# A change to a kernel

A Trainium2 kernel in raw Bass. Each change is traced through the code before it is run; then its result is given, and at the end why.

## The inputs

From the reference program:

~~~python
D_MODEL = 1024
BATCH = 1
SEQ = 256
DEPTH = 2
DEC_BATCH = 8
DEC_SEQ = 1
PAST_LEN = 2048
PAGE_SIZE = 128
N_LAYERS_A = (DEPTH + 1) // 2
N_LAYERS_B = DEPTH // 2
DN_HEADS = 8
DN_DK = 128
DN_DV = 128
DN_QK_W = DN_HEADS * DN_DK
DN_V_W = DN_HEADS * DN_DV
CONV_WIDTH = 4
CONV_CH = 2 * DN_QK_W + DN_V_W
CHUNK = 64
POOL_WINDOWS = (2, 4, 8, 16)
POOL_GROUPS = len(POOL_WINDOWS)
POOL_W = D_MODEL
POOL_GW = POOL_W // POOL_GROUPS
POOL_BUF = max(POOL_WINDOWS) - 1
N_MEM = 256
X_HEADS = 4
X_DH = 128
X_W = X_HEADS * X_DH
D_FF = 2816
N_EXPERTS = 8
TOP_K = 2
D_FF_EXPERT = 3584
A_IN_W = CONV_CH + DN_V_W + 2 * DN_HEADS + X_W
A_MIX_W = DN_V_W + X_W
B_IN_W = POOL_W + X_W
B_MIX_W = POOL_W + X_W
EPS = 1e-6
kernel_name = "hybrid_deltanet_pool_memxattn_decode_step"
_drawn_inputs = setup_inputs
def setup_inputs(seed: int = 0) -> dict:
    key = jax.random.key(seed)
    ks = iter(jax.random.split(key, 40))
    def nrm(shape, scale):
        return jax.random.normal(next(ks), shape, jnp.float32) * scale
    def gain(shape):
        return 1.0 + nrm(shape, 0.1)
    na, nb = N_LAYERS_A, N_LAYERS_B
    return {
        'x_prompt': nrm((BATCH, SEQ, D_MODEL), 1.0),
        'x_sample': nrm((DEC_BATCH, DEC_SEQ, D_MODEL), 1.0),
        'state_dn': nrm((na, DEC_BATCH, DN_HEADS, DN_DK, DN_DV), 0.1),
        'state_dn_conv': nrm((na, DEC_BATCH, CONV_WIDTH - 1, CONV_CH), 1.0),
        'state_pool': nrm((nb, DEC_BATCH, POOL_BUF, POOL_W), 1.0),
        'cache_mem_k': nrm((DEPTH, DEC_BATCH, N_MEM, X_HEADS, X_DH), 1.0),
        'cache_mem_v': nrm((DEPTH, DEC_BATCH, N_MEM, X_HEADS, X_DH), 1.0),
        'mem_prompt': nrm((BATCH, N_MEM, D_MODEL), 1.0),
        'a_norm1': gain((na, D_MODEL)),
        'a_w_in': nrm((na, D_MODEL, A_IN_W), D_MODEL ** -0.5),
        'a_conv_w': nrm((na, CONV_WIDTH, CONV_CH), CONV_WIDTH ** -0.5),
        'a_a_log': jnp.log(jax.random.uniform(next(ks), (na, DN_HEADS), jnp.float32, 1.0, 16.0)),
        'a_dt_bias': -4.0 + nrm((na, DN_HEADS), 0.5),
        'a_o_norm': gain((na, DN_DV)),
        'a_w_out': nrm((na, A_MIX_W, D_MODEL), A_MIX_W ** -0.5),
        'a_norm2': gain((na, D_MODEL)),
        'a_ffn_wi': nrm((na, D_MODEL, 2 * D_FF), D_MODEL ** -0.5),
        'a_ffn_wo': nrm((na, D_FF, D_MODEL), D_FF ** -0.5),
        'b_norm1': gain((nb, D_MODEL)),
        'b_w_in': nrm((nb, D_MODEL, B_IN_W), D_MODEL ** -0.5),
        'b_pool_w': nrm((nb, POOL_GROUPS, POOL_GW, POOL_GW), POOL_GW ** -0.5),
        'b_pool_scale': gain((nb, POOL_W)),
        'b_w_out': nrm((nb, B_MIX_W, D_MODEL), B_MIX_W ** -0.5),
        'b_norm2': gain((nb, D_MODEL)),
        'b_router': nrm((nb, D_MODEL, N_EXPERTS), D_MODEL ** -0.5),
        'b_moe_wi': nrm((nb, N_EXPERTS, D_MODEL, 2 * D_FF_EXPERT), D_MODEL ** -0.5),
        'b_moe_wo': nrm((nb, N_EXPERTS, D_FF_EXPERT, D_MODEL), D_FF_EXPERT ** -0.5),
        'm_norm': gain((DEPTH, D_MODEL)),
        'm_w_k': nrm((DEPTH, D_MODEL, X_W), D_MODEL ** -0.5),
        'm_w_v': nrm((DEPTH, D_MODEL, X_W), D_MODEL ** -0.5),
        'final_norm': gain((D_MODEL,)),
    }
def setup_inputs(seed=0):
    import zlib
    import numpy as np
    out = dict(_drawn_inputs(seed))
    spreads = {}
    factors = {}
    for name, (base, spread) in spreads.items():
        noise = np.random.default_rng([zlib.crc32(name.encode()), seed]).standard_normal(out[name].shape)
        drawn = base * np.exp(spread * noise) if base else spread * noise
        out[name] = __import__('jax').numpy.asarray(drawn.astype(out[name].dtype))
    for name, factor in factors.items():
        out[name] = (out[name] * factor).astype(out[name].dtype)
    return out
~~~

## The kernel

This version passes the check below. Parts that the changes do not touch are left out, as marked.

~~~python
from contextlib import ExitStack
import numpy as np
import concourse.bass as bass
from concourse import mybir
F32 = mybir.dt.float32
F32R = mybir.dt.float32r
I32 = mybir.dt.int32
ALU = mybir.AluOpType
ACT = mybir.ActivationFunctionType
AX = mybir.AxisListType.X
P = 128
D = 1024
KD = D // P
SEQ, NS = 256, 8
# ... lines 15 to 17 left out
CW = 4
CT = 24
PRE = CW - 1 + SEQ + CW * NS
ACTW = PRE - (CW - 1)
# ... lines 22 to 32 left out
SG, SL = 3, 32
C = SG * SL
ROUNDS = -(-T // C)
PW = 15
# ... lines 37 to 40 left out
DSET = 2
ARENA = DRAW * DCH + DSET * 2 * DCH
WREG = 28672
FQ = FE // 8
UCH = 4 * FQ
XCH = 2 * D
NUP, NDOWN = 4 * KD, KE // 2
PERX = NUP + NDOWN
RUP, RDOWN = WREG // UCH, WREG // XCH
RSTART = WREG // 2
assert RUP * UCH == WREG and RDOWN * XCH == WREG and NUP % RUP == 0 and NDOWN == RDOWN
# ... lines 52 to 57 stand in the diff
         ("a_out", 8, 12 * P, True), ("wi", 22, 2048, True),
         ("wo", 16, FT // 2 * P, True), ("b_in", 6, 2048, True), ("vc1", 1, 2048, False), ("b_out", 8, 12 * P, True)]
POOL_ORDER = [6, 7, 4, 5, 2, 3, 0, 1]
# ... lines 61 to 69 left out
DENSE = [(kind, i) for kind, n, _, _ in KINDS for i in range(n)]
ND = len(DENSE)
AT = {c: n for n, c in enumerate(DENSE)}
WIDTH = {kind: w for kind, _, w, _ in KINDS}
SPLIT = {kind: x for kind, _, _, x in KINDS}
HALVED = [n for n, (kind, _) in enumerate(DENSE) if SPLIT[kind]]
TURN = {n: q for q, n in enumerate(HALVED)}
# ... lines 77 to 89 left out
def build(nc, ins, outs):
    ctx = ExitStack()
    with ctx:
# ... lines 93 to 115 left out
        PP = [ctx.enter_context(nc.psum_tensor(f"PP{i}", [P, 1024], F32)) for i in range(4)]
        def bank(b):
            return PP[b // 2][:, (b % 2) * 512:(b % 2) * 512 + 512]
# ... lines 119 to 125 left out
        def cut(buf, at, n):
            return buf[:, at:at + n]
# ... lines 128 to 150 left out
        def gat_(name, off, n, dt=F32):
            return nc.alloc_sbuf_tensor_at(name, [P, n], dt, offset=gbase + 4 * off)
        gen = gat_("gen", 0, GEN)
# ... lines 154 to 196 left out
        DS = SC + 4096
        kq = cut(gen, DS, 128).rearrange("p (n c) -> p n c", c=2)
        v64 = cut(gen, DS + 128, 64)
        kqd = cut(gen, DS + 192, 64)
# ... lines 201 to 205 left out
        own16 = cut(gen, DS + 1728, 16)
# ... lines 207 to 216 left out
        pst = cut(ring, arena, 8 * 135)
        assert KD * PCOL == 3192 and 5240 + KD * NS * PW <= 6400 and 7552 + 2 * T <= SCN
        pfix = cut(small, 512, 128)
# ... lines 220 to 228 stand in the diff
        xrow = cut(gen, 13312, SG * 2 * P)
        hT = cut(gen, 3072, SG * KE * SL)
        home = [cut(hbuf, 0, D), cut(hbuf, D, D), cut(gen, 14400, D)]
        gfin = cut(gen, 15424, D)
        y1 = [cut(gen, D * t, D) for t in range(3)]
        y2 = [cut(gen, o, D) for o in (10240, 11264, 13312)]
        ysq = [cut(gen, o, D) for o in (4096, 5120, 7680)]
        yth, ytl = gat_("yth", 3072, D, F32R), gat_("ytl", 6656, D, F32R)
        esil = [cut(ubuf, FQ * i, FQ) for i in range(SG)]
        hslot = [cut(gen, 6656 + FQ * i, FQ) for i in range(SG)]
        spread = gat_("spread", 8704, 384, F32R)
        chosen = cut(gen, 9088, 3 * C)
# ... lines 241 to 274 left out
        chunk_loaded = [sem(f"chunk_loaded{i}") for i in range(RUP)]
        slot_loaded = [sem(f"slot_loaded{i}") for i in range(DRAW)]
        names = {}
        def s(name):
            if name not in names:
                names[name] = sem(name)
            return names[name]
# ... lines 282 to 293 left out
        def dense_high(a, n):
            x, q = arrived(a, n), TURN[n]
            if q >= DSET:
                name, count = read_by(HALVED[q - DSET])
                a.wait_ge(s(name), count)
            a.activation(halves(n)[0], x, ACT.Copy).then_inc(s("d_hi"), 1)
        def dense_low(v, n):
            v.wait_ge(s("d_hi"), TURN[n] + 1)
            high, low = halves(n)
            v.tensor_tensor(low, draw[n % DRAW][:, 0:WIDTH[DENSE[n][0]]], high.bitcast(F32), ALU.subtract)\
                .then_inc(s("d_lo"), 1)
        def up_of(c):
            return cut(ring, (RSTART + c % RUP * UCH) % WREG, UCH)
        def down_of(j):
# ... lines 308 to 319 stand in the diff
                for q in range(4):
                    n = 16 * r + 4 * q + g
                    sl = state[:, n * P:(n + 1) * P]
                    ins_ = v.scalar_tensor_tensor(out=sl, in0=sl, scalar=sgb[:, n:n + 1], in1=bank(4 + g)[:, q * P:(q + 1) * P],
                                                  op0=ALU.mult, op1=ALU.add)
                ins_.then_inc(s("state_new"), 1)
        @block.sync
        def _(sp):
            sp.dma_start(gains[:, :], ins["gains"]).then_inc(s("memory_loaded"), 16)
            for n, (kind, i) in enumerate(DENSE):
# ... lines 330 to 338 left out
                def cached(kind_, x, home_):
                    sp.dma_start(idle[home_], ins[kind_][x]).then_inc(chunk_loaded[4 + home_], 16)
# ... lines 341 to 369 left out
                if (kind, i) == ("b_in", 4):
                    sp.wait_ge(s("wo_mm"), 2 * KD)
                    for x in range(4):
                        sp.dma_start(cache_of(x), ins["kc1"][x]).then_inc(chunk_loaded[x], 16)
                if (kind, i) == ("b_out", 0):
                    for x in range(4):
                        sp.wait_ge(s("cache_mm"), 9 + x)
                        sp.dma_start(cache_of(x), ins["vc1"][x] if x else ins["pool"][0]).then_inc(chunk_loaded[x], 16)
                if n >= DRAW:
                    old = n - DRAW
                    name, count = ("d_lo", TURN[old] + 1) if SPLIT[DENSE[old][0]] else read_by(old)
                    sp.wait_ge(s(name), count)
                sp.dma_start(draw[n % DRAW][:, 0:WIDTH[kind]], ins[kind][i]).then_inc(slot_loaded[n % DRAW], 16)
            def load_up(e, c):
                sp.dma_start(up_of(c), ins["w_up"][bass.ds(e * NUP + c, 1)].rearrange("a p n -> p (a n)"))\
                    .then_inc(chunk_loaded[UP_SEM[c % RUP]], 16)
            def load_down(e, j):
                sp.dma_start(down_of(j), ins["w_down"][bass.ds(e * NDOWN + j, 1)].rearrange("a p n -> p (a n)"))\
                    .then_inc(chunk_loaded[j], 16)
# ... lines 389 to 411 left out
            sp.wait_ge(s("xt_tok"), 3)
# ... lines 413 to 437 left out
        def _(pool):
# ... lines 439 to 459 left out
            for i in range(NST + 1):
                pool.dma_start(step_rows[i].rearrange("p (j n) -> p j n", j=4), zrow[0:C].unsqueeze(1).to_broadcast([C, 4, 256]))\
# ... lines 462 to 469 left out
            pool.dma_start(poolbuf, ins["poolbuf"]).then_inc(s("poolbuf_loaded"), 16)
            pool.wait_ge(s("pool_state"), 2)
# ... lines 472 to 479 stand in the diff
            for t in range(3):
                n = P if t < 2 else NS
                for j in range(2):
                    pool.indirect_dma_start(rows, bass.IndirectOffsetOnAxis(place_i[0:n, 3 * j + t:3 * j + t + 1], 0),
                                            xtok[0:n, t, :], None).then_inc(s("rows_written"), 16)
            pool.wait_ge(s("y_out"), 1)
            pool.dma_start(step_rows[NST], yslot[0:C]).then_inc(s("y_stored"), 16)
# ... lines 487 to 489 left out
            with pool.Fori(0, last_step) as st:
                pool.wait_ge(s("xs_ready"), st + 1)
                following = step_rows[bass.ds(st + 1, 1)].rearrange("a (s p) n -> p (a s) n", s=SG)
                for q in range(4):
                    pool.dma_start(xrow[SL * q:SL * (q + 1)].rearrange("p (s c) -> p s c", s=SG), following[:, :, 2 * P * q:2 * P * (q + 1)])\
                        .then_inc(s("xrow_loaded"), 16)
                pool.wait_ge(s("y_out"), st + 2)
                pool.dma_start(step_rows[bass.ds(st, 1)].rearrange("a p n -> p (a n)"), yslot[0:C]).then_inc(s("y_stored"), 16)
# ... lines 498 to 506 left out
        def _(a):
            own = [0]
            def link(ins_):
                own[0] += 1
                ins_.then_inc(s("act_own"), 1)
# ... lines 512 to 514 left out
            def high(dst, src, n, tiles, ready):
                for k in tiles:
                    ready(k)
                    a.activation(dst[:, k * n:(k + 1) * n], src[:, k, :], ACT.Copy).then_inc(s("m_hi"), 1)
# ... lines 519 to 524 left out
            def memory_high(l):
                for k in range(KD):
                    g = (GM0, GM1)[l] + k
                    a.activation(memh[l][:, k * NM:(k + 1) * NM], memT[:, k, :], ACT.Copy, scale=gains[:, g:g + 1]).then_inc(s("m_hi"), 1)
            x = arrived(a, 0)
            a.activation(halves(0)[0][:, 0:DCH // 2], x[:, 0:DCH // 2], ACT.Copy).then_inc(s("m_hi"), 1)
            a.activation(halves(0)[0][:, DCH // 2:DCH], x[:, DCH // 2:DCH], ACT.Copy).then_inc(s("d_hi"), 1)
# ... lines 532 to 558 left out
            a.activation(gba[:, 0:2, :], bank(1)[:, 0:32].rearrange("p (t c) -> p t c", t=2), ACT.Copy).then_inc(s("gba_out"), 1)
            a.activation(gba[0:NS, 2, :], bank(1)[0:NS, 32:48], ACT.Copy).then_inc(s("gba_out"), 1)
# ... lines 561 to 568 left out
            def history(m0, m1):
                cb = convio[:, 0:576].rearrange("p (m b j) -> p m b j", m=CT, b=NS)
                for b in range(NS):
                    a.activation(smp[:, m0:m1, b, 0:CW - 1], cb[:, m0:m1, b, :], ACT.Copy).then_inc(s("conv_rows"), 1)
# ... lines 573 to 585 left out
            def prompt_turned(l, t, src):
                a.wait_ge(s("att_tr"), 3 * l + t + 1)
                a.activation(PrT[l].rearrange("p (n t c) -> p n t c", t=2, c=P)[:, :, t, :],
                             src[:, :].rearrange("p (n c) -> p n c", c=P), ACT.Copy).then_inc(s("att_pt"), 1)
# ... lines 590 to 593 left out
            def sample_weights(l, src):
                a.wait_ge(s("att_tr"), 3 * l + 3)
                a.activation(p_diag[l].rearrange("p (m f) -> p m f", m=MT * XH)[:, :, 0:NS * NS:NS + 1],
                             src[:, 0:MT * P].rearrange("p (m r) -> p m r", r=32)[:, :, 0:NS], ACT.Copy).then_inc(s("sat_in"), 1)
# ... lines 598 to 673 left out
            for lv in range(1, NLVL):
                for st in range(4):
                    a.wait_ge(s("dl_tt"), 4 * (lv - 1) + st + 1)
                    a.activation(half(Tb[st // 2], st % 2), bank(st), ACT.Copy).then_inc(s("dl_t"), 1)
                for st in range(4):
                    a.wait_ge(s("dl_xx"), 4 * (lv - 1) + st + 1)
                    a.activation(half(Xb[st // 2], st % 2), bank(st), ACT.Copy).then_inc(s("dl_x"), 1)
                if lv == 1:
                    a.wait_ge(s("sd_rows"), 2)
                    a.activation(urow, bank(6)[:, 0:P], ACT.Copy).then_inc(s("sd_row"), 1)
            def inverted(c):
                for g in range(2):
                    a.wait_ge(s("dl_uu"), 2 * c + g + 1)
                    a.activation(half(Tb[c], g), bank(2 * c + g), ACT.Copy).then_inc(s("dl_u"), 1)
# ... lines 688 to 699 left out
            a.activation(cat_h[:, H:H + XH, :], cat[:, H:H + XH, :], ACT.Copy).then_inc(s("m_hi"), 1)
            a.wait_ge(s("dl_o"), 1)
            a.activation(cat[:, 0:H, parts[0]], PP[3][:, :].rearrange("p (m c) -> p m c", m=H), ACT.Copy).then_inc(s("dl_cat"), 1)
# ... lines 703 to 707 left out
            a.activation(cat_h[:, 0:H, parts[0]], cat[:, 0:H, parts[0]], ACT.Copy).then_inc(s("m_hi"), 1)
# ... lines 709 to 711 left out
            a.activation(cat[:, 0:H, SEQ - P:SEQ], PP[2][:, :].rearrange("p (m c) -> p m c", m=H), ACT.Copy).then_inc(s("dl_cat"), 1)
# ... lines 713 to 716 left out
            for i in range(2):
                a.wait_ge(s("on_done"), 2 + i)
                a.activation(cat_h[:, 4 * i:4 * i + 4, parts[1]], cat[:, 4 * i:4 * i + 4, parts[1]], ACT.Copy).then_inc(s("m_hi"), 1)
            a.wait_ge(s("state_stored1"), 32)
            dense_high(a, AT["a_out", 1])
            def residual_norm(i, last, b):
                for t in range(KD):
# ... lines 724 to 726 left out
                    a.wait_ge(s("h_new"), (i - 2) * KD + t + 1)
# ... lines 728 to 735 left out
            for f in range(FT):
# ... lines 737 to 742 left out
                a.activation(hidh[:, f * T:(f + 1) * T], hidf[f % 2], ACT.Copy).then_inc(s("hid_hi"), 1)
# ... lines 744 to 764 left out
            a.activation(cat_hb[:, H:H + XH, 0:SEQ], PP[0][:, :].rearrange("p (m c) -> p m c", m=XH), ACT.Copy).then_inc(s("m_hi"), 1)
# ... lines 766 to 780 left out
            for t in range(KD - DSET):
                next_high(AT["b_out", t])
                if t == 4:
# ... lines 784 to 786 left out
                    a.activation(home[2][0:NS, 0:512], bank(5)[0:NS, :], ACT.Copy).then_inc(s("xt_out"), 1)
# ... lines 788 to 791 left out
            for t in range(2):
                token_square(t, 1, slice(512, D))
            token_square(2, 1, slice(0, 512)).then_inc(s("norm_sq"), 1)
# ... lines 795 to 809 stand in the diff
            last_step = a.value_load(nsteps_i[0:1, 1:2], min_val=E - 1, max_val=NST - 1)
            def expert(st, last):
                for b in range(2):
                    if b:
                        a.wait_ge(s("up_h"), st * (2 * SG) + SG)
                    a.wait_ge(s("w_used"), st * PERX + (16 * b + KD))
                    for g in range(SG):
# ... lines 817 to 828 stand in the diff
            for t in range(3):
                n = P if t < 2 else NS
                a.wait_ge(s("y_sum"), 7 + t)
                link(a.activation(ysq[t][0:n, :], y1[t][0:n, :], ACT.Square, accum_out=ysum[0:n, t:t + 1]))
                a.activation(yroot[0:n, t:t + 1], ysum[0:n, t:t + 1], ACT.Sqrt, bias=epsc[0:n, 0:1], scale=1.0 / D)\
                    .then_inc(s("norm_rt"), 1)
        @block.vector
        def _(v):
            own = [0]
            def link(ins_):
                own[0] += 1
                ins_.then_inc(s("dve_own"), 1)
# ... lines 841 to 851 left out
            def add_squares(buf, i, n):
                for k in range(KD):
                    v.wait_ge(s("norm_sq"), i * KD + k + 1)
                    if k:
                        ins_ = v.tensor_tensor(buf[:, k * n:(k + 1) * n], buf[:, k * n:(k + 1) * n], buf[:, (k - 1) * n:k * n], ALU.add)
                        if k < KD - 1:
                            link(ins_)
                        else:
                            ins_.then_inc(s("norm_u"), 1)
# ... lines 861 to 887 left out
            v.tensor_tensor(halves(0)[1][:, DCH // 2:DCH], draw[0][:, DCH // 2:DCH], halves(0)[0][:, DCH // 2:DCH].bitcast(F32),
                            ALU.subtract).then_inc(s("d_lo"), 1)
# ... lines 890 to 974 left out
            def convolved(g):
# ... lines 976 to 980 left out
                for j in range(CW):
                    for m in range(2 * g, 2 * g + 2):
# ... lines 983 to 985 left out
                        ins_ = v.tensor_scalar(act[:, m, :], pre[:, m, 0:ACTW], tap, None, ALU.mult) if j == 0 else \
                            v.scalar_tensor_tensor(out=act[:, m, :], in0=pre[:, m, j:j + ACTW], scalar=tap,
                                                   in1=act[:, m, :], op0=ALU.mult, op1=ALU.add)
                        ins_.then_inc(s("conv_tap") if j < CW - 1 else s("conv_done"), 1)
# ... lines 990 to 1028 left out
            for b in range(NS):
                ins_ = v.tensor_copy(cio[:, :, 3 + 3 * b:6 + 3 * b], smp[:, :, b, 1:CW])
            ins_.then_inc(s("conv_state"), 1)
# ... lines 1032 to 1043 left out
            def sample_columns():
# ... lines 1045 to 1047 left out
                v.tensor_copy(kq[:, :, 0].rearrange("p (b x) -> p b x", x=H), cols64(8))
                v.tensor_copy(kq[:, :, 1].rearrange("p (b x) -> p b x", x=H), cols64(0))
                v.memset(kpad, 0.0)
                v.memset(upad, 0.0)
                v.reduce_sum(own16, ident.rearrange("p (g c) -> p c g", g=4)[:, 0:16, :], AX)
                link(v.tensor_copy(as_bx(v64), cols64(16)))
                v.wait_ge(s("diag_zero"), 3)
                for c in range(2):
                    for g in range(4):
                        v.tensor_copy(kq_diag[:, 32 * g + c:32 * g + c + 130 * 15 + 1:130], kq[:, g:DBH:4, c])
                v.tensor_copy(padded(kpad), by_group(kq[:, :, 0]))
                v.tensor_tensor(kqd, kq[:, :, 0], kq[:, :, 1], ALU.mult).then_inc(s("sd_cols"), 1)
            def level_mask(lv, c):
                if lv == 1:
                    v.wait_ge(s("dl_um"), 2 * c + 2)
                if lv >= 2:
                    v.wait_ge(s("dl_xx"), 4 * (lv - 2) + 2 * c + 2)
                mask = consts[:, CLVL + lv * P:CLVL + (lv + 1) * P].unsqueeze(1).to_broadcast([P, H, P])
                v.tensor_tensor(heads(MLb[c]), heads(MTb[c]), mask, ALU.mult).then_inc(s("dl_ml"), 1)
            def first_level(c):
                level_mask(0, c)
                v.wait_ge(s("dl_ml"), c + 1)
                for g in range(2):
                    v.tensor_tensor(heads(Ub[c])[:, 4 * g:4 * g + 4, :], ident.unsqueeze(1).to_broadcast([P, 4, P]),
                                    heads(MLb[c])[:, 4 * g:4 * g + 4, :], ALU.subtract).then_inc(s("dl_um"), 1)
            def decay_mask(c):
                v.wait_ge(s("dl_grow"), c + 1)
                v.tensor_tensor(heads((MLb[0], Ub[1])[c]), heads(PP[2 * c][:, :]), neg.unsqueeze(1).to_broadcast([P, H, P]), ALU.add)\
# ... lines 1076 to 1118 left out
            def sample_rows():
# ... lines 1120 to 1124 left out
                link(v.tensor_tensor(u64, v64, t64, ALU.subtract))
# ... lines 1126 to 1130 left out
                v.tensor_tensor(cat[:, 0:H, SEQ:T].rearrange("p x b -> p b x"), as_bx(t64), as_bx(qku), ALU.add)\
                    .then_inc(s("sd_cat"), 1)
            def block(r):
                if r == 0:
                    v.wait_ge(s("sd_row"), 3)
                if r >= 2:
                    v.wait_ge(s("sd_outer"), 4 * (r - 1))
                v.tensor_tensor(ublk[r % 2].rearrange("p (n c) -> p n c", c=P), urow.unsqueeze(1).to_broadcast([P, 4, P]),
                                own16[:, 4 * r:4 * r + 4].unsqueeze(2).to_broadcast([P, 4, P]), ALU.mult).then_inc(s("sd_blk"), 1)
            for lv in range(1, NLVL):
                if lv == 1:
                    sample_rows()
                if lv == 2:
                    block(0)
                if 2 <= lv < 5:
# ... lines 1146 to 1150 left out
                for st in range(4):
                    v.wait_ge(s("dl_du"), 4 * (lv - 1) + st + 1)
                    u_half = Ub[st // 2][:, st % 2 * 512:(st % 2 + 1) * 512]
                    v.tensor_tensor(u_half, u_half, bank(st), ALU.subtract).then_inc(s("dl_um"), 1)
# ... lines 1155 to 1175 left out
            v.tensor_tensor(Xb[1], vtok[1], Xb[1], ALU.subtract).then_inc(s("dl_r"), 1)
# ... lines 1177 to 1186 left out
            for i in range(2):
                ev = cat[:, 0:H, parts[1]].rearrange("p (r j) t -> p j r t", j=4)[:, 2 * i:2 * i + 2]
                rows_ = PP[2 + i][:, :].rearrange("p (j f) -> p j f", j=2)[:, :, 0:2 * tail_].rearrange("p j (r t) -> p j r t", r=2)
                ins_ = v.tensor_tensor(ev, ev, rows_, ALU.mult)
            ins_.then_inc(s("on_done"), 2)
# ... lines 1192 to 1196 left out
            v.tensor_tensor(Sb, Sb, PP[0][:, :], ALU.add).then_inc(s("S_done"), 1)
            dense_low(v, AT["a_out", 1])
            v.wait_ge(s("kv_S_stored"), 80)
            def residual(name, chunks, banks, i, g):
                for t in range(KD):
# ... lines 1202 to 1204 left out
                    v.tensor_tensor(h[:, t, :], h[:, t, :], bank(banks[t])[:, 0:T], ALU.add).then_inc(s("h_new"), 1)
# ... lines 1206 to 1209 left out
            def scaled(i, t, g):
# ... lines 1211 to 1216 left out
                if t:
                    ins_ = v.tensor_tensor(sq[:, t * T:(t + 1) * T], sq[:, t * T:(t + 1) * T], sq[:, (t - 1) * T:t * T], ALU.add)
                    if t < KD - 1:
                        link(ins_)
                    else:
                        ins_.then_inc(s("norm_u"), 1)
            residual("aout", 1, [2, 3, 4, 5, 6, 7, 0, 1], 2, GA2)
            inverse_root(2, rs, T)
            def hidden_low(f):
                v.wait_ge(s("hid_hi"), f + 1)
                sl = slice(f * T, (f + 1) * T)
                v.tensor_tensor(hidl[:, sl], hidf[f % 2], hidh[:, sl].bitcast(F32), ALU.subtract).then_inc(s("hid_lo"), 1)
# ... lines 1229 to 1261 left out
            for b in range(NS):
                ins_ = v.tensor_copy(psv[:, :, b, 0:PW], pbv[:, :, b, :])
# ... lines 1264 to 1276 left out
            def pool_less(n, m0, w, own_, frm):
# ... lines 1278 to 1288 left out
                v.tensor_tensor(out[:, :, 0:16], fx, own_[:, :, PW:PW + 16], ALU.subtract).then_inc(s("pool_d"), 1)
# ... lines 1290 to 1296 left out
            def pool_low(n):
                for q in range(2 * n, 2 * n + 2):
# ... lines 1299 to 1301 left out
                    v.scalar_tensor_tensor(out=cat_lb[:, m, :], in0=bank(POOL_BANK[q])[:, 0:T], scalar=gains[:, GPS + m:GPS + m + 1],
                                           in1=cat_hb[:, m, :].bitcast(F32), op0=ALU.mult, op1=ALU.subtract).then_inc(s("m_lo"), 1)
# ... lines 1304 to 1339 left out
            for b in range(NS):
                ins_ = v.tensor_copy(pstv[:, :, PW + PW * b:PW + PW * (b + 1)], psv[:, :, b, 1:PW + 1])
            ins_.then_inc(s("pool_state"), 1)
            v.memset(picked, 0.0)
            v.memset(tsum, 1.0).then_inc(s("zeroed"), 1)
            for t in range(KD):
                v.wait_ge(s("bout_mm"), t + 1)
                v.tensor_tensor(h[:, t, :], h[:, t, :], bank(OUT_BANK[t])[:, 0:T], ALU.add).then_inc(s("h_new"), 1)
# ... lines 1348 to 1365 left out
            v.tensor_tensor(tsum[:, 0:3], tsum[:, 0:3], tsum[:, 3:6], ALU.add).then_inc(s("norm_ss"), 1)
            v.wait_ge(s("norm_rt"), 5)
            link(v.reciprocal(tinv, troot))
            def token_rows(t):
                n = P if t < 2 else NS
                v.scalar_tensor_tensor(out=xtok[0:n, t, :], in0=PP[t][:, :] if t < 2 else home[2][0:n, :],
                                       scalar=tinv[0:n, t:t + 1], in1=grow2[0:n, :], op0=ALU.mult, op1=ALU.mult)\
                    .then_inc(s("xt_tok"), 1)
# ... lines 1374 to 1378 left out
            link(v.tensor_scalar(rr[6], sel, 1e4, -1e4, ALU.mult, ALU.add))
            link(v.tensor_tensor(posx, pos.rearrange("p (t e) -> p t e", t=3)[:, :, 0],
                                 rr[6].rearrange("p (t e) -> p t e", t=3)[:, :, 0], ALU.add))
            for t in range(3):
# ... lines 1383 to 1394 stand in the diff
            for r in range(1, ROUNDS):
                link(v.scalar_tensor_tensor(out=cnt8[:, 9:10], in0=cnt8[:, 8:9], scalar=float(r * C), in1=cnt8[:, 9:10],
# ... lines 1397 to 1406 stand in the diff
            v.tensor_tensor(rr[1].rearrange("p (t e) -> p t e", t=3), rr[1].rearrange("p (t e) -> p t e", t=3),
                            tinv.unsqueeze(2).to_broadcast([P, 3, E]), ALU.mult).then_inc(s("rt_sub"), 1)
# ... lines 1409 to 1411 left out
            link(v.tensor_tensor(by_token(far), by_token(pos), iota[:, 0:E].unsqueeze(1).to_broadcast([P, 3, E]), ALU.add))
            v.tensor_scalar(rr[6], pos, C - 0.5, float((E - 1) * C), ALU.is_gt, ALU.mult)
            v.tensor_scalar(rr[7], pos, 2 * C - 0.5, float((E - 1) * C), ALU.is_gt, ALU.mult)
            link(v.scalar_tensor_tensor(out=by_token(far), in0=iota[:, 0:E].unsqueeze(1).to_broadcast([P, 3, E]),
                                        scalar=float(C - 1), in1=by_token(far), op0=ALU.mult, op1=ALU.add))
            link(v.tensor_tensor(far, far, rr[6], ALU.add))
            link(v.tensor_tensor(far, far, rr[7], ALU.add))
# ... lines 1419 to 1437 left out
            def last_rows():
# ... lines 1439 to 1445 left out
                for t in range(3):
                    v.tensor_scalar(chosen[:, t * C:(t + 1) * C], iota[:, 0:C], row_late[:, t:t + 1], None, ALU.is_equal)\
                        .then_inc(s("disp"), 1)
            def collect(t, j):
# ... lines 1450 to 1455 left out
                v.scalar_tensor_tensor(out=y1[t][0:n, :], in0=(y1, y2)[j][t][0:n, :], scalar=share[0:n, 3 * j + t:3 * j + t + 1],
                                       in1=(home, y1)[j][t][0:n, :], op0=ALU.mult, op1=ALU.add).then_inc(s("y_sum"), 1)
            def rows_out(st, last):
                z1, z2 = bank(6), bank(7)
                for h in range(2):
                    v.tensor_copy(yslot[2 * SL:C, 512 * h:512 * (h + 1)], z2[64 * h:64 * h + SL, :]).then_inc(s("y_part"), 1)
                for h in range(2):
# ... lines 1463 to 1465 left out
                    ins_ = v.tensor_tensor(half, half, z2[64 * h + SL:64 * (h + 1), :], ALU.add)
                    if last:
                        ins_.then_inc(s("y_part"), 1)
                    elif h:
                        ins_.then_inc(s("y_out"), 1)
            def expert(st, last):
                for b in range(2):
# ... lines 1473 to 1476 left out
                    for g in range(SG):
                        v.wait_ge(s("up_sil"), st * (2 * SG) + (n0 + g + 1))
                        v.tensor_tensor(hslot[g], esil[g], bank(SG + g)[:, 0:FQ], ALU.mult).then_inc(s("up_h"), 1)
                    for g in range(SG):
                        v.wait_ge(s("up_h"), st * (2 * SG) + (n0 + g + 1))
                        at_ = g * KE * SL + b * FQ
                        ins_ = v.transpose(hT[:, at_:at_ + FQ], hslot[g])
                    ins_.then_inc(s("h_turned"), 1)
# ... lines 1485 to 1490 left out
                else:
                    v.wait_ge(s("xrow_loaded"), st * 64 + 64)
                    for g in range(SG):
                        ins_ = v.transpose(xs[:, g * 2 * P:(g + 1) * 2 * P], xrow[:, g * 2 * P:(g + 1) * 2 * P])
                    ins_.then_inc(s("xs_ready"), 1)
                v.wait_ge(s("w_used"), st * PERX + PERX)
                v.wait_ge(s("y_stored"), st * 16 + 16)
# ... lines 1498 to 1506 stand in the diff
                expert(st, False)
            expert(last_step, True)
            def last_part(t, n):
                v.wait_ge(s("pos_mm"), t + 3)
                v.wait_ge(s("y_sum"), 4 + t)
                v.scalar_tensor_tensor(out=y1[t][0:n, :], in0=PP[t][0:n, :], scalar=share_last[0:n, t:t + 1],
                                       in1=y1[t][0:n, :], op0=ALU.mult, op1=ALU.add).then_inc(s("y_sum"), 1)
# ... lines 1514 to 1525 left out
        def _(t_):
# ... lines 1527 to 1758 left out
            brow(1, PP[2])
            pe.wait_ge(s("dl_pt"), 2)
            tokens(1, 16, PP[3])
            pe.wait_ge(s("dl_kt"), 1)
            tokens(1, 8, PP[0])
            pe.wait_ge(s("dl_mt"), 4)
            pe.wait_ge(s("sd_cols"), 1)
            pe.wait_ge(s("state_loaded"), 64)
            for n in range(DBH):
                g = n % 4
                mm = pe.matmul(bank(4)[32 * g:32 * g + 32, 0:P], kq_diag[:, 32 * n:32 * (n + 1)], state[:, n * P:(n + 1) * P],
                               start=(n < 4), stop=(n >= DBH - 4))
            mm.then_inc(s("sd_mm"), 1)
            pe.matmul(bank(5)[:, 0:64], ones[:, :], kqd, start=True, stop=True)
            pe.wait_ge(s("dl_vt"), 2)
            pe.transpose(bank(6)[:, 0:P], kpad, ident).then_inc(s("sd_rows"), 1)
            def outer(r):
                pe.wait_ge(s("sd_blk"), r + 1)
                if r == 0:
                    pe.wait_ge(s("sd_cat"), 1)
                for g in range(4):
                    if r:
                        pe.wait_ge(s("state_new"), 4 * (r - 1) + g + 1)
                    pe.matmul(bank(4 + g), krow[32 * g:32 * g + 32, :], ublk[r % 2][32 * g:32 * g + 32, :], start=True, stop=True)\
# ... lines 1783 to 1890 left out
            for f in range(FT):
# ... lines 1892 to 1896 left out
                for g in range(2):
                    if f == 0:
                        pe.wait_ge(s("h_new"), KD - 1 + g)
# ... lines 1900 to 1917 left out
            def b_tile(t):
# ... lines 1919 to 1921 left out
                elif t:
                    pe.wait_ge(s("h_new"), KD + t + 1)
                tile(bank(B_BANK[t])[:, 0:T], w, (t % 2) * P, (uh[2], ul[2]), T, square,
                     ready=(lambda i: base_b + i + 1) if t == 0 else None).then_inc(s("bin_mm"), 1)
            def in_ring(x, count):
                pe.wait_ge(chunk_loaded[x], 16 * count)
# ... lines 1928 to 1938 left out
            def routed(k):
                pe.wait_ge(s("h_new"), 2 * KD + max(k + 1, 2))
                if k == 4:
                    pe.wait_ge(s("xt_out"), 1)
# ... lines 1943 to 1948 left out
                if k == KD - 1:
                    pe.matmul(bank(4)[:, 0:3 * E], ones[:, :], pick[:, 0:1].to_broadcast([P, 3 * E]), start=False, stop=True)                        .then_inc(s("logits_mm"), 1)
# ... lines 1951 to 1990 left out
            for t in range(KD):
                w = weights(AT["b_out", t], 12)
                if t >= 4:
                    pe.wait_ge(s("h_new"), 2 * KD + t - 1)
# ... lines 1995 to 1999 left out
                    routed(t - 1)
            routed(KD - 1)
# ... lines 2002 to 2007 stand in the diff
                pe.matmul(pos[:, (j + 1) * E:4 * E].rearrange("p (n e) -> p n e", n=n), ones[:, :],
# ... lines 2009 to 2029 stand in the diff
                pe.wait_ge(chunk_loaded[i], st * (16 * LOADS[i]) + 16 * (EARLIER[i] + lap + 1))
            def expert(st, last):
                def up(c):
                    b, k = c // 16, c % KD
                    landed(st, UP_SEM[c % RUP], c // RUP)
                    w = up_of(c)
                    for g in range(SG):
                        for q in range(4):
                            at_ = (g * KD + k) * SL
                            mm = pe.matmul(bank((c // KD % 2) * SG + g)[SL * q:SL * (q + 1), 0:FQ], xs[:, at_:at_ + SL],
# ... lines 2040 to 2058 left out
                pe.wait_ge(s("xs_ready"), st + 1)
                for c in range(NUP):
                    if c == 16:
                        pe.wait_ge(s("up_sil"), st * (2 * SG) + SG)
                    if c == 24:
                        pe.wait_ge(s("up_h"), st * (2 * SG) + SG)
                    up(c)
                if last:
                    pe.wait_ge(s("disp"), 6)
                    pe.wait_ge(s("up_sil"), st * (2 * SG) + (SG + 1))
                    for t in range(3):
                        mm = pe.transpose(bank(0)[0:C, t * P:(t + 1) * P], chosen[:, t * C:(t + 1) * C], ident)
# ... lines 2071 to 2073 left out
                    if j in (0, NDOWN // 2):
                        pe.wait_ge(s("h_turned"), st * 2 + (1 if j == 0 else 2))
                    down(j)
# ... lines 2077 to 2091 stand in the diff
    from concourse.bass_utils import run_bass_kernel_spmd
    f = {k: np.asarray(v) for k, v in inputs.items()}
    def fm(x):
# ... lines 2095 to 2112 left out
    J, I = i[:, None], i[None, :]
# ... lines 2114 to 2164 left out
    S = o["S"].reshape(P, H, P).transpose(1, 0, 2)[None, None]
# ... lines 2166 to 2173 left out
~~~

## The check

Each version is built for the chip and then run in the instruction-level simulator with its race detector on. The run must end, and the outputs must be finite and agree with the reference within bounds. A version can fail by a data race, a semaphore race, a deadlock, NaN or inf, wrong values, a read of memory that it has not written, or a refusal by the build. The simulator fills memory that was never written with NaN and refuses most reads of bytes that still belong to an earlier tile.

## Change 1, to the kernel above

~~~diff
--- before.py
+++ after.py
@@ -52,6 +52,7 @@
 assert RSTART % UCH == 0 and RSTART % XCH == 0
 UP_SEM = [0, 1, 2, 3, 4, 5, 6, 14, 7, 8, 9, 10, 11, 12, 13, 15]
 LOADS = [3] * RDOWN + [2] * (RUP - RDOWN)
+GATHER_BANK = [4, 6, 7]
 EARLIER = [2, 2, 2, 2, 3, 3, 2] + [0] * 9
 NLVL = 7
 KINDS = [("mkv", 8, 2048, True), ("a_in", 18, 2048, True),
@@ -220,9 +221,7 @@
         xtok = cut(gen, 0, 3 * D).rearrange("p (t c) -> p t c", t=3)
         xs = cut(gen, 10240, SG * KD * SL)
         yslot = cut(gen, 12288, D)
-        disp = gat_("disp", 13312, 3 * C, F32R)
-        xth = gat_("xth", 3072, 3 * D, F32R)
-        xtl = gat_("xtl", 6656, 3 * D, F32R)
+        disp = cut(gen, 13312, 3 * C)
         grow2 = cut(gen, 15424, D)
         sqx = [[cut(ubuf, 0, 512), cut(ubuf, 512, 512)], [cut(ubuf, D, 512), cut(ubuf, D + 512, 512)],
                [cut(gen, 9728, 512), cut(gen, 16448, 512)]]
@@ -308,12 +307,6 @@
             return cut(ring, (RSTART + j * XCH) % WREG, XCH)
         def cache_of(x):
             return cut(ring, ARENA + x * 2048, 2048)
-        def by_quarters(t, n):
-            return xtok[0:n, t, :].rearrange("p (q k i) -> p k q i", q=4, k=KD)
-        def turned_view(x, t, n):
-            return x[0:n, t * D:(t + 1) * D].rearrange("p (k q i) -> p k q i", q=4, k=KD)
-        def gathered(out):
-            return out[:, :].rearrange("p (k n) -> p k n", n=P)[:, :, 0:C].rearrange("p k (s c) -> p s k c", s=SG)
         def new_state(v, r):
             for g in range(4):
                 v.wait_ge(s("sd_outer"), 4 * r + g + 1)
@@ -472,8 +465,7 @@
             store(outs["pool"], pst)
             pool.wait_ge(s("pm_mm"), KD)
             pool.wait_ge(s("bin_mm"), 12)
-            for x in (xth, xtl):
-                pool.memset(x[:, 2 * D:3 * D].bitcast(F32), 0.0).then_inc(s("rest_zero"), 1)
+            pool.memset(xtok[:, 2, :], 0.0).then_inc(s("rest_zero"), 1)
             pool.wait_ge(s("rows_zeroed"), 16 * (NST + 1))
             pool.wait_ge(s("xt_tok"), 3)
             pool.wait_ge(s("places"), 1)
@@ -795,15 +787,8 @@
             a.activation(home[2][0:NS, 512:D], bank(5)[0:NS, :], ACT.Copy).then_inc(s("xt_out"), 1)
             a.wait_ge(s("norm_ss"), 5)
             a.activation(troot, tsum[:, 0:3], ACT.Sqrt, bias=epsc[:, 0:1], scale=1.0 / D).then_inc(s("norm_rt"), 1)
-            a.wait_ge(s("rest_zero"), 2)
-            for t in range(3):
-                n = P if t < 2 else NS
-                a.wait_ge(s("xt_tok"), t + 1)
-                a.activation(turned_view(xth, t, n), by_quarters(t, n), ACT.Copy).then_inc(s("xt_hi"), 1)
             for t in range(2):
                 a.activation(home[t], PP[t][:, :], ACT.Copy).then_inc(s("xt_out"), 1)
-            a.wait_ge(s("gat_mm"), 1)
-            a.activation(xs.rearrange("p (s k c) -> p s k c", s=SG, k=KD), gathered(PP[3]), ACT.Copy).then_inc(s("xt_out"), 1)
             a.wait_ge(s("rt_sub"), 2)
             a.activation(rr[1], rr[1], ACT.Exp).then_inc(s("gate_exp"), 1)
             a.wait_ge(s("steps_known"), 1)
@@ -817,12 +802,12 @@
                         a.activation(esil[g], bank(g)[:, 0:FQ], ACT.Silu).then_inc(s("up_sil"), 1)
                 if last:
                     a.wait_ge(s("pos_mm"), 2)
-                    a.activation(spread[0:C, :], bank(0)[0:C, 0:384], ACT.Copy).then_inc(s("xt_hi"), 1)
+                    a.activation(spread[0:C, :], bank(0)[0:C, 0:384], ACT.Copy).then_inc(s("spread_set"), 1)
                     a.activation(yroot[:, 0:1], epsc[:, 0:1], ACT.Sqrt)
                     for g in range(2):
                         a.wait_ge(s("y_part"), st * 2 + (g + 3))
                         a.activation(yth[0:C, g * 512:(g + 1) * 512], yslot[0:C, g * 512:(g + 1) * 512], ACT.Copy)\
-                            .then_inc(s("xt_hi"), 1)
+                            .then_inc(s("y_hi"), 1)
             with a.Fori(0, last_step) as st:
                 expert(st, False)
             expert(last_step, True)
@@ -1383,12 +1368,8 @@
                 v.tensor_scalar(disp[:, t * C:(t + 1) * C], iota[:, 0:C], posx[:, t:t + 1], None, ALU.is_equal).then_inc(s("disp"), 1)
             token_rows(1)
             v.wait_ge(s("xt_out"), 2)
+            v.wait_ge(s("rest_zero"), 1)
             token_rows(2)
-            v.wait_ge(s("rest_zero"), 2)
-            for t in range(3):
-                n = P if t < 2 else NS
-                v.wait_ge(s("xt_hi"), t + 1)
-                v.tensor_tensor(turned_view(xtl, t, n), by_quarters(t, n), turned_view(xth, t, n).bitcast(F32), ALU.subtract).then_inc(s("xt_lo"), 1)
             v.tensor_copy(cnt8[:, 0:8], posb[:, 3 * E:4 * E])
             link(v.memset(cnt8[:, 9:10], 1.0))
             link(v.reduce_max(cnt8[:, 8:9], cnt8[:, 0:8], AX))
@@ -1397,10 +1378,10 @@
                                             op0=ALU.is_gt, op1=ALU.add))
             v.tensor_copy(nsteps_i[:, 0:1], cnt8[:, 9:10])
             v.tensor_scalar(nsteps_i[:, 1:2], cnt8[:, 9:10], float(E), -1.0, ALU.mult, ALU.add).then_inc(s("steps_known"), 1)
-            v.wait_ge(s("gat_mm"), 2)
-            v.wait_ge(s("xt_out"), 5)
-            xs4 = xs.rearrange("p (s k c) -> p s k c", s=SG, k=KD)
-            v.tensor_tensor(xs4, xs4, gathered(PP[2]), ALU.add).then_inc(s("xs_ready"), 1)
+            v.wait_ge(s("gat_mm"), 1)
+            for g in range(SG):
+                ins_ = v.transpose(xs[:, g * 2 * P:(g + 1) * 2 * P], bank(GATHER_BANK[g])[:, 0:2 * P])
+            ins_.then_inc(s("xs_ready"), 1)
             link(v.reduce_max(mx[:, 0:3], lg, AX))
             link(v.tensor_tensor(rr[1].rearrange("p (t e) -> p t e", t=3), lg, mx[:, 0:3].unsqueeze(2).to_broadcast([P, 3, E]),
                                  ALU.subtract))
@@ -1498,9 +1479,9 @@
                 rows_out(st, last)
                 if last:
                     for g in range(2):
-                        v.wait_ge(s("xt_hi"), g + 5)
+                        v.wait_ge(s("y_hi"), g + 1)
                         v.tensor_tensor(ytl[0:C, g * 512:(g + 1) * 512], yslot[0:C, g * 512:(g + 1) * 512],
-                                        yth[0:C, g * 512:(g + 1) * 512].bitcast(F32), ALU.subtract).then_inc(s("xt_lo"), 1)
+                                        yth[0:C, g * 512:(g + 1) * 512].bitcast(F32), ALU.subtract).then_inc(s("y_lo"), 1)
             v.wait_ge(s("xt_out"), 4)
             v.wait_ge(s("consts_loaded"), 80)
             with v.Fori(0, last_step) as st:
@@ -2002,6 +1983,11 @@
             pos = bank(6)[:, 0:4 * E]
             pe.wait_ge(s("h_new"), 3 * KD)
             pe.matmul(pos, ones[:, :], pick[:, 0:1].to_broadcast([P, 4 * E]), start=True, stop=False)
+            pe.wait_ge(chunk_loaded[0], 16 * EARLIER[0] + 16)
+            def unread(count):
+                for _ in range(count):
+                    pe.matmul(bank(7), up_of(0)[:, 0:P], up_of(0)[:, 0:512], start=True, stop=True)
+            unread(2)
             pe.wait_ge(s("rt_sub"), 1)
             for j in range(2):
                 n = 3 - j
@@ -2009,21 +1995,17 @@
                           picked[:, j * E:(j + 1) * E].unsqueeze(1).to_broadcast([P, n, E]), start=False, stop=False)
             pe.matmul(pos[:, 3 * E:4 * E], ones[0:NS, :], picked[0:NS, 2 * E:3 * E], start=False, stop=False)
             pe.matmul(pos, stri, picked, start=False, stop=True).then_inc(s("pos_mm"), 1)
-            pe.wait_ge(s("h_new"), 3 * KD)
-            pe.wait_ge(s("xt_out"), 2)
-            pe.wait_ge(chunk_loaded[0], 16 * EARLIER[0] + 16)
-            for _ in range(4):
-                pe.matmul(bank(5), up_of(0)[:, 0:P], up_of(0)[:, 0:512], start=True, stop=True)
-            pe.wait_ge(s("disp"), 3)
-            pe.wait_ge(s("rest_zero"), 2)
-            for x, done, out in ((xth, "xt_hi", PP[3]), (xtl, "xt_lo", PP[2])):
-                pe.wait_ge(s(done), 3)
-                for k in range(KD):
-                    for t in range(3):
-                        mm = pe.matmul(out[:, k * P:k * P + C], x[:, t * D + k * P:t * D + (k + 1) * P], disp[:, t * C:(t + 1) * C], start=(t == 0), stop=(t == 2))
-                mm.then_inc(s("gat_mm"), 1)
+            unread(2)
+            pe.wait_ge(s("rest_zero"), 1)
+            for t in range(3):
+                pe.wait_ge(s("disp"), t + 1)
+                pe.wait_ge(s("xt_tok"), t + 1)
+                for g in range(SG):
+                    for q in range(4):
+                        mm = pe.matmul(bank(GATHER_BANK[g])[SL * q:SL * (q + 1), 0:2 * P], disp[:, t * C + g * SL:t * C + (g + 1) * SL],
+                                       xtok[:, t, 2 * P * q:2 * P * (q + 1)], start=(t == 0), stop=(t == 2))
+            mm.then_inc(s("gat_mm"), 1)
             pe.wait_ge(s("xt_out"), 4)
-            pe.wait_ge(s("xt_tok"), 2)
             pe.wait_ge(s("steps_known"), 1)
             last_step = pe.value_load(nsteps_i[0:1, 1:2], min_val=E - 1, max_val=NST - 1)
             def landed(st, i, lap):
@@ -2077,15 +2059,15 @@
             with pe.Fori(0, last_step) as st:
                 expert(st, False)
             expert(last_step, True)
-            pe.wait_ge(s("xt_hi"), 4)
+            pe.wait_ge(s("spread_set"), 1)
             for t in range(3):
                 n = P if t < 2 else NS
                 for g in range(2):
-                    for x, done, had in ((yth, "xt_hi", 5), (ytl, "xt_lo", 4)):
+                    for x, done in ((yth, "y_hi"), (ytl, "y_lo")):
                         if t == 0:
-                            pe.wait_ge(s(done), g + had)
+                            pe.wait_ge(s(done), g + 1)
                         mm = pe.matmul(PP[t][0:n, g * 512:(g + 1) * 512], spread[0:C, t * P:t * P + n], x[0:C, g * 512:(g + 1) * 512],
-                                       start=(done == "xt_hi"), stop=(done == "xt_lo"))
+                                       start=(done == "y_hi"), stop=(done == "y_lo"))
                 mm.then_inc(s("pos_mm"), 1)
 def kernel(**inputs):
     import concourse.bacc as bacc
~~~

### Trace

1. The diff in order. GATHER_BANK = [4, 6, 7]. `disp` becomes plain F32 at gen 13312 and xth/xtl go. Pool zeroes `xtok[:, 2, :]`, with one `rest_zero`. ACT loses the high copies, their `xt_tok` waits, and the `xs` copy (`xt_out` 5). `spread_set`, `y_hi` and `y_lo` replace late counts of `xt_hi`/`xt_lo`. DVE waits `rest_zero` before token_rows(2), loses xtl, and builds `xs` by three transposes from PSUM. PE moves the wait on chunk_loaded[0] ahead of `rt_sub`, sends four unread products to bank 7, and gathers F32 into banks 4, 6, 7. The tail of PE uses the new names.

2. Layout of the gather. For t, g, q the output is `bank(GATHER_BANK[g])[SL * q:SL * (q + 1), 0:2 * P]`: 32 partitions at 0, 32, 64 or 96, 256 fp32 (1024 bytes, half a bank). Stationary `disp[:, t*96+g*32 : +32]` is [128, 32], moving `xtok[:, t, 256q:256q+256]` is [128, 256], both F32. First trip g=0, q=0: slots 0..31, features 0..255. Last, g=2, q=3: slots 64..95, features 768..1023, partitions 96..127. Legal column tiles, within 512 columns.

3. Does `v.transpose` give the old `xs`? PSUM row 32q+c, column 32k+i holds slot c, feature 256q+32k+i. A 32×32 block transpose puts it at partition 32q+i, column g*256+32k+c. The removed view was `(q k i)`, with output `p s k c`: the same place. The loop also makes xs from xrow with this form. VectorE may read fp32 PSUM.

4. Accumulation. For each g and q, start occurs at t=0 and stop at t=2. The Trainium skill's PSUM page says a first matmul clears bits over the bank times the written quadrant; each (g, q) owns one bank-quadrant, so interleaved groups clear nobody else's bits. At t=1 and t=2 every product adds. Good.

5. Zero rows. Token tile 2 has 8 real rows, but matmul reads 128. Pool zeroes gen 2048..3071; DVE waits `rest_zero` 1, then token_rows(2) writes rows 0..7 and increments `xt_tok` to 3; PE waits `rest_zero` 1 and `xt_tok` 3. For rows 8..127, disp is a comparison, finite, as it was when multiplied by the old zero rows. No NaN from here.

6. What lived at gen 2048..3071 when Pool zeroes it? The old targets were gen 5120..6143 and 8704..9727. Pool has waited `pool_state` 2, `pm_mm` 8 and `bin_mm` 12. The assert `KD * PCOL == 3192` suggests a pool buffer of that size; its last printed reader, `psv[:, :, b, 1:PW + 1]`, increments `pool_state`. The gen map is left out, so no conflict can be shown.

7. Bank 6 first holds `pos`. PE's t=0 gather starts once `disp` is 1 and `xt_tok` is 1, earlier than before. Is `posb` still read from bank 6 at `v.tensor_copy(cnt8[:, 0:8], posb[...])`? In the old code PE wrote PP[3] after `xt_hi` 3 with nothing ordering it against this copy, and the old version was race free; so posb cannot be in bank 6. Likewise `lg` was read after PP[2] had been overwritten, so it is not in bank 4. Both products start after disp, which follows the reads of the counts.

8. Bank 7: the unread products follow `h_new` 24, so output sums have been read. They and the gather are PE writes in queue order. The last two unread come before the first start of the gather. Bank 5 is no longer written, so the removed wait on `xt_out` 2 protects nothing there.

9. Deadlock? PE now needs chunk_loaded[0] at 16*2+16 = 48 before `pos_mm`. SP has `wait_ge(s("xt_tok"), 3)`, which follows pos_mm through disp. If chunk 0 were loaded after it, a cycle would form. The initial loads stand in left-out lines. gfin shares gen 15424 with grow2, which explains that SP wait without involving chunk 0. Nothing printed makes the cycle.

10. Counts. `xt_out` ends at 4 (two home[2] halves, home[0], home[1]); DVE and PE wait 4. gat_mm reaches 1, DVE waits 1. y_hi: ACT 1 and 2, DVE g+1, PE g+1; y_lo likewise. spread_set 1. disp 3, then last_rows to 6, PE waits 6. All reachable and monotone.

11. The removed ACT waits. `a.activation(home[t], PP[t][:, :])` used to follow `xt_tok` 3; it now follows only `norm_ss` 5 and the Sqrt. DVE's token_rows(0) and (1) read PP[0] and PP[1] from `norm_rt` 5 on. Both engines may read banks 0 to 3 together. The skill's PSUM page reports that even two reads on one bank and quadrant collide on silicon. Neither writes, so by data alone there is no race; whether the simulator's detector counts two reads, the Trainium skill does not say.

12. The same copies write home[0] and home[1] in hbuf, where h probably lived. Could PE still read h? norm_ss 5 follows the squares of the token rows, which follow the transposes. Whether the last logits product also precedes it rests on left-out lines of routed and of DVE. token_rows does not read hbuf.

13. Reuse afterwards. xrow overlays disp at 13312, loaded after `xs_ready` 1, which follows gat_mm. The experts' bank writes need `xs_ready` 1, which follows the three PSUM transposes. y1 overlays xtok much later, behind the expert work. For t=1, PE waits `disp` 2 and `xt_tok` 2, matching the DVE writes.

14. Weighing. Gather, layout, zeroing and counts agree. The riskiest new access is ACT's early copy from PP[0] and PP[1] into home: against DVE it is read beside read, and against PE's reads of h the `norm_ss` chain is the line that closes it as far as is printed. A bank conflict is the leading failure, then a deadlock over chunk 0. The forecast is a pass, with real doubt.

Verdict before the run: it passes the check (chance of passing: 64 in 100).

### Result

The version failed with a data race.

~~~text
PsumBankConflict: PSUM bank conflict (core 0): DVE READ(PP0) and the earlier Activation READ(PP0) both use PSUM bank 0, partitions 0-31, and nothing orders them: the earlier instruction is Activation instruction #470 and engine DVE is only synchronized with Activation instructions through #469.
Prior Instruction I-2636 : ACT Activation out=[dt.float32@hbuf_set:[[2112, 128], [1, 1024]]] in=[dt.float32@PP0_set:[[1024, 128], [1, 1024]], 0, 1, 0] func=ActivationFunctionType.Copy  update:S[xt_out]++1
Current Instruction I-4129 : DVE TensorScalarPtr wait:S[consts_loaded]>=64 out=[dt.float32@gen_64_set:[[17068, 128], [1, 1024]]] in=[dt.float32@PP0_set:[[1024, 128], [1, 1024]], dt.float32@small_set+592:[[840, 128], [1, 1]], dt.float32@gen_64_set+15424:[[17068, 128], [1, 1024]]] op0=AluOpType.mult reverse0=False op1=AluOpType.mult reverse1=False apply_transpose=False is_tensor_scalar_addr=False is_scalar_tensor_tensor=True is_tensor_tensor_scan=False negate_second_output=False  update:S[xt_tok]++1
~~~

## Why change 1 failed

Another version passed the same check. Against the failing version (the hunks that bear on the fault; 7 others are left out):

~~~diff
--- before.py
+++ after.py
@@ -788,6 +788,7 @@
             a.wait_ge(s("norm_ss"), 5)
             a.activation(troot, tsum[:, 0:3], ACT.Sqrt, bias=epsc[:, 0:1], scale=1.0 / D).then_inc(s("norm_rt"), 1)
             for t in range(2):
+                a.wait_ge(s("xt_tok"), t + 1)
                 a.activation(home[t], PP[t][:, :], ACT.Copy).then_inc(s("xt_out"), 1)
             a.wait_ge(s("rt_sub"), 2)
             a.activation(rr[1], rr[1], ACT.Exp).then_inc(s("gate_exp"), 1)
~~~

The change deletes ACT's loop with `a.wait_ge(s("xt_tok"), t + 1)` along with the high copies inside it. That wait also ordered the next lines, `a.activation(home[t], PP[t][:, :], ACT.Copy)`, after DVE's `token_rows(0)`, `token_rows(1)` and `token_rows(2)`. Without it, ACT goes from the Sqrt that increments `norm_rt` straight to reading PP0. DVE's token_rows(0) follows `v.wait_ge(s("norm_rt"), 5)`, which covers the Sqrt but not the copy after it. That fits the message: DVE is synchronized through Activation #469, and the copy is #470. PP0 is banks 0 and 1, and both instructions read [1, 1024] on 128 partitions; the message names bank 0, partitions 0-31.

The rule comes from the message and from the Trainium skill's PSUM page: two engines on one bank and quadrant conflict even when both only read.

The printed hunk of the repair puts the wait back per tile, so the copy of PP[t] follows DVE's read of PP[t]. This orders the accesses and is a real cure. A chip would be harmed if the reads overlap: the page measured ScalarE-read with VectorE-read raising PSUM_COLLISION, with wrong data for the readers.

The trace in hindsight. Step 11 found the exact pair and left it open: "Neither writes, so by data alone there is no race; whether the simulator's detector counts two reads, the Trainium skill does not say." The check's own list does not mention reads, but the PSUM page says reads against reads are included, and the step had just cited that measurement. The printed `v.wait_ge(s("norm_rt"), 5)`, beside the removed `a.wait_ge(s("xt_tok"), t + 1)`, showed that nothing ordered the copy against token_rows.

Step 14 then called the access "read beside read", cited a `norm_ss` chain that concerns hbuf and not this pair, and forecast a pass while ranking a bank conflict as the leading failure.

Step 7 holds: in the old code PE's writes to PP[3] waited for `disp` 3, `rest_zero` 2 and `xt_hi` 3, none of which follows the `cnt8` copy of `posb`, and DVE waited for `gat_mm` only after that copy. With no order either way in a version that passed, `posb` cannot be in bank 6. Step 9's deadlock is not what the run reported.

To carry over. When a removed block carried a semaphore wait, check each later instruction on that engine for what the wait ordered, and treat two engines reading one PSUM bank and quadrant as a conflict that needs an order.
